# A change to a kernel

A Trainium2 kernel in raw Bass. Each change is traced through the code before it is run; then its result is given, and at the end why.

## The inputs

From the reference program:

~~~python
D_MODEL = 1024
BATCH = 1
SEQ = 512
DEPTH = 2
N_HEADS = 16
N_KV_HEADS = 2
HEAD_DIM = 64
GROUP = N_HEADS // N_KV_HEADS
ROT_DIM = HEAD_DIM // 4
ROPE_THETA = 500000.0
WINDOW = 128
BLOCK = 128
CONV_CH = D_MODEL // 2
CONV_WIDTH = 31
D_FF = -(-(8 * D_MODEL) // (3 * 256)) * 256
EPS = 1e-6
Q_W = N_HEADS * HEAD_DIM
KV_W = N_KV_HEADS * HEAD_DIM
IN_W = Q_W + 2 * KV_W + 2 * CONV_CH + 2 * D_MODEL
SPLITS = tuple(int(s) for s in np.cumsum([Q_W, KV_W, KV_W, CONV_CH, CONV_CH, D_MODEL])[:])
DEPTH_2 = 1
CHUNK = 128
RET_HEADS = 4
RET_DK = 128
RET_DV = 256
RET_QK_W = RET_HEADS * RET_DK
RET_V_W = RET_HEADS * RET_DV
SGU_GROUPS = 4
SGU_W = 1024
SGU_GW = SGU_W // SGU_GROUPS
D_FF_2 = 2816
CONV_W = 3
ROPE_BASE = 10000.0
IN_SPLITS = (RET_QK_W, RET_QK_W, RET_V_W, RET_V_W, SGU_W, SGU_W, D_MODEL, D_MODEL)
IN_W_2 = sum(IN_SPLITS)
_drawn_inputs = setup_inputs
def setup_inputs(seed=0):
    out = dict(first_inputs(seed))
    for name, value in second_inputs(seed + 1).items():
        if name != "x":
            out[name + "_2"] = value
    return out
def setup_inputs(seed=0):
    import zlib
    import numpy as np
    out = dict(_drawn_inputs(seed))
    spreads = {}
    factors = {'norm_mix': 3.009,
     'q_norm': 8.0,
     'k_norm': 8.0,
     'sinks': 18.089,
     'conv_ln_g': 3.41,
     'conv_ln_b': 3.681,
     'sgu_ln_b_2': 20.338,
     'b_spatial_2': 19.359,
     'conv_b_2': 4.06,
     'sgu_ln_g_2': 5.611,
     'g_post_mix_2': 3.79,
     'g_pre_ffn_2': 3.029,
     'g_post_ffn_2': 4.334}
    for name, (base, spread) in spreads.items():
        noise = np.random.default_rng([zlib.crc32(name.encode()), seed]).standard_normal(out[name].shape)
        drawn = base * np.exp(spread * noise) if base else spread * noise
        out[name] = __import__('jax').numpy.asarray(drawn.astype(out[name].dtype))
    for name, factor in factors.items():
        out[name] = (out[name] * factor).astype(out[name].dtype)
    return out
~~~

## The kernel

This version passes the check below. Parts that the changes do not touch are left out, as marked.

~~~python
from contextlib import ExitStack, contextmanager
import concourse.bass as bass
from concourse import mybir
import numpy as np
ALU = mybir.AluOpType
ACT = mybir.ActivationFunctionType
F32 = mybir.dt.float32
F32R = mybir.dt.float32r
P = 128
D = 1024
T = 512
KT = D // P
TB = T // P
DEPTH = 2
# ... lines 15 to 19 left out
FF = 2816
FT = FF // P
# ... lines 22 to 25 left out
DWIN = T + (TB - 1) * P
CH = 2048
# ... lines 28 to 37 left out
SILU = "silu_and_others"
L_UG, L_KV, L_QG, L_GB, L_CO, L_OUT, L_GU, L_DOWN = 4, 2, 8, 4, 2, 4, 22, 16
L_CHUNKS = L_UG + L_KV + L_QG + L_GB + L_CO + L_OUT + L_GU + L_DOWN
S_SV, S_U, S_SGU, S_RET, S_AR, S_RO, S_OUT, S_UP, S_DOWN = 4, 4, 8, 12, 4, 4, 4, 22, 11
L_MM = 58
KEPT = 12
DOWN_ORDER = tuple(range(KEPT, FT)) + tuple(range(KEPT))
S_CHUNKS = S_SV + S_U + S_SGU + S_RET + S_AR + S_RO + S_OUT + S_UP + S_DOWN
N_CHUNKS = DEPTH * L_CHUNKS + S_CHUNKS
C_ID, C_MASK = 0, 128
C_N = 384
A_QN, A_KN, A_SINK, A_CW, A_CB, A_LG, A_LB, A_GF, A_GN = 0, 1, 2, 18, 142, 146, 150, 154, 162
A_N = 170
B_GP, B_GF, B_GO, B_DL, B_G0, B_CV = 0, 8, 16, 24, 32, 40
B_N = B_CV + 8 * FT
class Loops:
# ... lines 54 to 62 left out
    def loop(self, start, end):
        key = (self.name, self.n_loops)
        self.n_loops += 1
        strides = self.strides.setdefault(key, {})
        with self.eng.Fori(start, end) as i:
            outer = {k: (c.base, c.n) for k, c in self.counts.items()}
            for k, c in self.counts.items():
                if strides.get(k, 0):
                    c.base, c.n = self.eng.snap(c.base + c.n + (i - start) * strides[k]), 0
            before = {k: c.n for k, c in self.counts.items()}
            yield i
            for k, c in self.counts.items():
                strides[k] = c.n - before.get(k, 0)
        for k, c in self.counts.items():
            base, n = outer.get(k, (0, 0))
            c.base, c.n = base, n + (end - start) * strides[k]
# ... lines 79 to 81 left out
    def up(self, by=1):
        self.n += by
        return by
    def skip(self, by=1):
        self.n += by
    def next(self, by=1):
        self.n += by
        return self.base + self.n
    def now(self, back=0):
        return self.base + (self.n - back)
def program(nc, W, X, CONST, PARL, PARS, ROPE1, ROPE2, SGT, DIST, GOUT, OUT, strides):
    with ExitStack() as ctx:
        def sb(name, shape, dt=F32):
            return ctx.enter_context(nc.sbuf_tensor(name, shape, dt))
        def phase(*tensors):
            made = []
            with ExitStack() as inner:
                for name, shape, dt in tensors:
                    made.append(inner.enter_context(nc.sbuf_tensor(name, shape, dt)))
            return made
        raw = sb("w_raw", [P, 2, CH])
        whi = sb("w_hi", [P, 2, CH], F32R)
        (wsum,) = phase(("w_sum", [P, 2, CH], F32))
        wlo = sb("w_lo", [P, 2, CH], F32R)
# ... lines 106 to 110 left out
        pars = sb("pars", [P, B_N])
        rstd = sb("rstd", [P, T])
# ... lines 113 to 115 left out
        tA = sb("tA", [P, T + 2])
        tB = sb("tB", [P, T + 2])
        tC = sb("tC", [P, T])
# ... lines 119 to 135 left out
        _, actf = phase(("act_hi_", [P, FT, T], F32R), ("act", [P, FT, T], F32))
        early = [P, 3, KT // 2, T // 2]
        erh, erl = phase(("early_hi", early, F32R), ("early_lo", early, F32R))
        _, erf = phase(("early_hi_", early, F32R), ("early", early, F32))
        (ga, y, apad, qr, _, kd, _, va, _, pr, pt, _, rope1) = phase(
            ("gate_a", [P, KT, T], F32), ("conv_y", [P, CT, T], F32), ("conv_in", [P, CT, PADW], F32),
            ("q", [P, 2, T], F32), ("q_pad", [P, 2, T], F32), ("k", [P, 2, T], F32),
            ("k_pad", [P, 2, T], F32), ("v", [P, TB, 2, 128], F32), ("v_pad", [P, TB, 4, 128], F32),
            ("probs", [P, 2, 4, 256], F32), ("probs_turned", [P, 2, 896], F32), ("probs_pad", [P, 2, 896], F32),
            ("rope1", [P, 2, T], F32))
        _, _, cvh, _, gb2, gb4, gb3, mh, ml, cvl, gb67, gb01, gb5 = phase(
# ... lines 147 to 152 left out
        (us, sv, _, _, gtab, btab, st, _, bsp, wspr) = phase(
            ("u_gelu", [P, KT, T], F32), ("sv", [P, TB, D], F32), ("sv_pad", [P, TB, D], F32),
            ("sv_pad_", [P, TB, D], F32), ("sgu_g", [P, D], F32), ("sgu_b", [P, D], F32),
            ("bn", [P, TB, 2, 6], F32), ("sgu_pad", [P, 2 * D - TB * 2 * 6], F32),
            ("sgu_bias", [P, SGU_G, P], F32), ("w_sp", [P, SGU_G, P], F32))
        _, _, _, yh, yl = phase(
# ... lines 159 to 166 left out
        _, _, dist = phase(("msgu_d", [P, KT, T], F32), ("og_d", [P, KT // 2, T], F32), ("dist", [P, 2, DWIN], F32))
        _, _, ogh, ogl, ar = phase(
# ... lines 169 to 171 left out
        def psum(name, shape):
            return ctx.enter_context(nc.psum_tensor(name, shape, F32))
        mm = [psum("mm0", [P, T]), psum("mm1", [P, T])]
# ... lines 175 to 178 left out
        def sem(name):
            return ctx.enter_context(nc.semaphore(name))
        s_x0 = sem("first_tile_loaded")
        s_xk = [sem("second_tile_loaded"), sem("third_tile_loaded"), sem("fourth_tile_loaded"),
                sem("two_tiles_loaded"), sem("x_loaded")]
        s_more = sem("first_more_loaded")
# ... lines 185 to 189 left out
        s_raw = [sem("raw_loaded0"), sem("raw_loaded1")]
# ... lines 191 to 194 left out
        s_mmf = sem("tile_taken")
        s_ms = sem("misc_ready")
        s_msf = sem("misc_taken")
        s_fn = sem("scalar_value")
        s_val = sem("vector_value")
# ... lines 200 to 233 left out
        s_do = sem("vector_own")
# ... lines 235 to 249 left out
        s_sh = sem("weight_operand_high")
        s_so = sem("weight_operand_ready")
        s_ds = sem("weight_sum_by_vector")
        s_su = sem("weight_sum_by_pool")
        s_sm = sem("strassen_product_ready")
# ... lines 255 to 262 left out
        TH = T // 2
# ... lines 264 to 274 left out
        def tile(t, m, lo=0, hi=T):
            if isinstance(m, int):
                return t[:, m, lo:hi]
            return t[:, bass.ds(m, 1), lo:hi].rearrange("p a t -> p (a t)")
# ... lines 279 to 283 left out
        OP = CH // 4
        A11, A12, A21, A22 = (slice(i * OP, (i + 1) * OP) for i in range(4))
# ... lines 286 to 293 left out
        def spot(t, n):
            return t[:, n // 4, n % 4 * OP:n % 4 * OP + OP]
        def spot_s4(p):
            return 5 + 2 * (p % 2)
        bank_x = [four[0][:, 0:TH], four[1][:, 0:TH]]
        bank_y = four[2][:, 0:TH]
        bank_z = [spf[1][:, 0:TH], spf[1][:, T:T + TH]]
        copy_1 = [tD[:, 0:TH], tD[:, TH:T]]
        copy_2 = [sq[:, 0, 0:TH], sq[:, 0, TH:T]]
        copy_5 = [tB[:, TH:T], sq[:, 1, 0:TH]]
        block = ctx.enter_context(nc.Block())
        @block.sync
        def _(e):
            L = Loops(e, "sp", strides)
            w_free, raw_q, k_in, k_turned = (L.count(s) for s in (s_w, s_qr, s_kr, s_kt))
            operands = L.count(s_so)
            def load_free(n, slot, read, cols=CH):
                e.wait_ge(s_so, read)
                e.dma_start(raw[:, slot, 0:cols],
                            W[bass.ds(n, 1), :, 0:cols].rearrange("a p c -> (a p) c")).then_inc(s_raw[slot], 16)
            def swap_pairs(dst, src):
                for to, at in ((0, 1), (1, 0)):
                    e.dma_start(dst[to:P:PAIR, :], src[at:P:PAIR, :]).then_inc(s_sw, 16)
            def swap_halves(dst, src, told):
                for to, at in ((slice(0, DK // 2), slice(DK // 2, DK)), (slice(DK // 2, DK), slice(0, DK // 2))):
                    e.dma_start(dst[to, :], src[at, :]).then_inc(told, 16)
            def load(n, slot, cols=CH):
                e.wait_ge(s_w, w_free.next())
                e.dma_start(raw[:, slot, 0:cols],
                            W[bass.ds(n, 1), :, 0:cols].rearrange("a p c -> (a p) c")).then_inc(s_raw[slot], 16)
            def stage(n0, pairs, cols=(CH, CH)):
                with L.loop(0, pairs) as i:
                    for c in range(2):
                        load(n0 + i * 2 + c, c, cols[c])
# ... lines 328 to 339 stand in the diff
            first_weights(slice(CH // 2, CH), s_rest)
            x_tiles(6, KT, s_xk[4])
            load(1, 1)
            e.dma_start(cst[:], CONST[:]).then_inc(s_cst, 16)
            with L.loop(0, DEPTH) as l:
                n = e.snap(l * L_CHUNKS)
                w_free.skip(1)
# ... lines 347 to 413 left out
            for j in range(2 * TB):
                b, cs = j // 2, slice(j % 2 * T, j % 2 * T + T)
# ... lines 416 to 419 left out
        def _(e):
# ... lines 421 to 424 left out
            made, done = L.count(s_su), L.count(s_sm)
# ... lines 426 to 449 left out
            e.memset(tC[:, 0:P], 1.0).then_inc(s_po, own.up())
            e.memset(tC[:, P:2 * P], 0.0).then_inc(s_po, own.up())
            e.wait_ge(s_po, own.now())
            for kv, r in enumerate(kv_rows):
                e.memset(tC[r, P + kv * HD:P + kv * HD + HD], 1.0).then_inc(s_po, own.up())
# ... lines 455 to 461 stand in the diff
                for c in range(QT):
                    q_scale()
# ... lines 464 to 466 left out
                    r.skip(16 * (before + extra))
                def weight_sums(a, fifth_done):
# ... lines 469 to 480 stand in the diff
                for r in raws:
                    r.skip(16 * (L_DOWN // 2))
                add_squares()
        @block.scalar
        def _(e):
            L = Loops(e, "act", strides)
            whi_out, tiles, half, taken = L.count(s_whi), L.count(s_mm), L.count(s_half), L.count(s_mmf)
            raws = [L.count(s_raw[0]), L.count(s_raw[1])]
            misc_taken, fn, val, own = L.count(s_msf), L.count(s_fn), L.count(s_val), L.count(s_ao)
            sqq, sq_out, added = L.count(s_sqq), L.count(s_sq), L.count(s_sum)
            scores, mxs, ex, turned, copied, gate = (L.count(s) for s in (s_s, s_m, s_e, s_pt, s_pc, s_ga))
            root, gel, par, r2 = L.count(s_rs), L.count(s_gel), L.count(s_par), L.count(s_r2)
            high, sums, summed = L.count(s_sh), L.count(s_ds), L.count(s_su)
            done, copies = L.count(s_sm), L.count(s_sc)
# ... lines 495 to 500 left out
            def prep(slot, cols=CH, after_half=False):
                e.wait_ge(s_raw[slot], raws[slot].next(16))
# ... lines 503 to 515 left out
            def inverse_root(src, dst, signal=None):
                e.activation(src, src, ACT.Ln).then_inc(s_ao, own.up())
                e.wait_ge(s_ao, own.now())
                told = signal or fn
# ... lines 520 to 556 left out
            def copy_turned(h):
                e.wait_ge(s_pt, turned.next())
                e.activation(pt[:, h, :], spf[h][:, 0:896], ACT.Copy).then_inc(s_pc, copied.up())
            def raw_query():
                e.wait_ge(s_mm, tiles.next())
                e.activation(sq[:, 0, :], mm[0][:], ACT.Square).then_inc(s_sqq, sqq.up())
                e.activation(ssum[:], mm[0][:], ACT.Copy, scale=parl[:, A_QN:A_QN + 1]).then_inc(s_qr, raw_q.up())
# ... lines 564 to 568 left out
            def first_hi(ks):
                for k in ks:
                    hi(xh[:, k, :], x[:, k, :], pars[:, B_G0 + k:B_G0 + k + 1])
# ... lines 572 to 577 stand in the diff
            e.wait_ge(s_x0, 32)
            first_hi((0,))
# ... lines 580 to 585 left out
            e.wait_ge(s_more, 16)
# ... lines 587 to 595 left out
            prep_rest()
            first_square(range(4, KT))
# ... lines 598 to 604 stand in the diff
                e.wait_ge(s_ao, own.now())
                e.activation(rstd[:], rstd[:], ACT.Exp, scale=-0.5).then_inc(s_fn, fn.up())
# ... lines 607 to 678 left out
                for t in range(CT):
                    e.wait_ge(s_val, val.next())
                    silu = e.activation(y[:, t, :], y[:, t, :], ACT.Silu, scale=parl[:, A_LG + t:A_LG + t + 1],
                                        bias=parl[:, A_LB + t:A_LB + t + 1])
                    if t % 2 == 0:
                        silu.then_inc(s_fn, fn.up())
                    else:
                        silu.then_inc(s_ao, own.up())
# ... lines 687 to 693 left out
                for m in range(KT):
# ... lines 695 to 697 left out
                    hi(mh[:, m, :], (tD, tB)[m % 2][:, 0:T])
                    if m % 4 == 3:
                        prep(m // 4)
                def high_of(n, src):
# ... lines 702 to 708 stand in the diff
                    e.wait_ge(s_raw[slot], raws[slot].next(16))
                def token_high(o, k, src, scale=1.0):
                    hi(token_operand(HIGH, o, k), src, scale)
                def first_weights():
                    landed(0)
                    e.wait_ge(s_mm, tiles.now())
                    high_of(0, raw[:, 0, A11])
                def first_sums():
                    for n in (1, 2):
                        e.wait_ge(s_ds, sums.next())
                        high_of_sum(n)
                    high_of(3, raw[:, 0, A12])
                for m in range(KT):
# ... lines 722 to 725 left out
                    if m == 5:
                        first_weights()
# ... lines 728 to 731 left out
                        token_high(T1, k, token_operand(SUM, T2, k), g)
                    else:
# ... lines 734 to 740 stand in the diff
                        token_high(B22, k, x[:, m, second_half], g)
                    e.wait_ge(s_sum, added.next())
                    square(x[:, m, :], m % 2)
                    if m == 5:
                        first_sums()
# ... lines 746 to 766 stand in the diff
                    landed(p % 2)
                    high_of(0, raw[:, p % 2, A11])
# ... lines 769 to 771 left out
                def silu():
                    e.wait_ge(s_val, val.next())
# ... lines 774 to 812 stand in the diff
                    e.activation(whi[:, slot, 0:HALF], raw[:, slot, 0:HALF], ACT.Copy).then_inc(s_whi, whi_out.up())
# ... lines 814 to 816 left out
                e.wait_ge(s_sm, done.now(-4))
                kept_high(0)
                kept_high(1)
                silu()
# ... lines 821 to 823 left out
                done.skip(7)
                for m in range(3, KEPT):
                    kept_high(m)
                def down(m, d, cols=HALF):
                    prep(0, min(cols, CH // 2) if cols == CH else cols, after_half=True)
                    if cols == CH:
                        prep_rest()
# ... lines 831 to 840 stand in the diff
                down(KT - 1, 1, CH)
                sum_hi()
            e.preload_act_table_set(LN_EXP)
# ... lines 844 to 859 left out
            for c in range(S_U):
                for d in range(2):
# ... lines 862 to 865 left out
                    e.activation(us[:, 2 * c + d, :], us[:, 2 * c + d, :], ACT.Gelu_apprx_tanh).then_inc(s_fn, fn.up())
            for c in range(KT // 2):
# ... lines 868 to 872 left out
                for ct in (2 * c, 2 * c + 1):
# ... lines 874 to 876 left out
                    e.activation(msgu[:, ct, :], msgu[:, ct, :], ACT.Sigmoid).then_inc(s_fn, fn.up())
# ... lines 878 to 884 stand in the diff
                    taken.skip(2)
            def decay_table(hd):
                e.wait_ge(s_val, val.next())
                e.activation(dtab[:, hd, :], dtab[:, hd, :], ACT.Exp).then_inc(s_fn, fn.up())
# ... lines 889 to 897 left out
            def head_squares():
                for d in range(2):
                    e.wait_ge(s_val, val.next())
                    e.activation(sq[:, d, :], (tC, tD)[d][:], ACT.Square).then_inc(s_fn, fn.up())
# ... lines 902 to 907 left out
            for hd in range(RH):
# ... lines 909 to 936 left out
                for m in (2 * hd, 2 * hd + 1):
                    e.activation(og[:, m, :], og[:, m, :], ACT.Silu).then_inc(s_fn, fn.up())
# ... lines 939 to 948 left out
            for m in range(2):
                e.wait_ge(s_mmf, taken.next())
                e.activation(ar[:, m, :], ar[:, m, :], ACT.Sigmoid).then_inc(s_fn, fn.up())
            def ret_gate(m, c, d):
# ... lines 953 to 957 left out
                e.wait_ge(s_mmf, taken.next())
# ... lines 959 to 965 stand in the diff
            for m in range(KT):
# ... lines 967 to 980 left out
            def new_x(m, hs, dst):
                e.wait_ge(s_val, val.next())
                hi(xh[:, m, hs], x[:, m, hs], pars[:, B_GF + m:B_GF + m + 1])
                e.activation(dst, x[:, m, hs], ACT.Square).then_inc(s_sqv, sqv.up())
# ... lines 985 to 1012 left out
            def gelu():
                taken.skip(2)
                e.wait_ge(s_val, val.next())
                e.activation(tC[:], tC[:], ACT.Gelu_apprx_tanh).then_inc(s_fn, fn.up())
# ... lines 1017 to 1022 left out
                act_high(m)
            def x_rows(b):
# ... lines 1025 to 1031 stand in the diff
            x_rows(0)
            next_weights(1)
            act_high(FT - 2)
# ... lines 1035 to 1037 left out
            act_high(FT - 1)
            e.preload_act_table_set(LN_EXP)
# ... lines 1040 to 1049 left out
        def _(e):
# ... lines 1051 to 1057 left out
            raw_q, sums, means, scale, dens = (L.count(s) for s in (s_qr, s_hs, s_hm, s_qn, s_rl))
# ... lines 1059 to 1061 left out
            highs, operands, wsums, summed = L.count(s_sh), L.count(s_so), L.count(s_ds), L.count(s_su)
            done, copies, products = L.count(s_sm), L.count(s_sc), L.count(s_sv)
# ... lines 1064 to 1099 left out
            def lo(dst, src, hi_, out=None):
                e.wait_ge(s_fn, fn.next())
                told = out or sub
# ... lines 1103 to 1152 left out
            def convolve(count):
                for t, j in taps[at[0]:at[0] + count]:
# ... lines 1155 to 1158 left out
                    else:
                        e.wait_ge(s_do, own.now(own.n - tapped[t]))
# ... lines 1161 to 1167 stand in the diff
                e.wait_ge(s_par, par.next(32))
                kraw = pr[:, 0, 0:2, :].rearrange("p a b -> p (a b)")
                krot = pr[:, 0, 2:4, :].rearrange("p a b -> p (a b)")
                vval = pr[:, 1, 0:2, :].rearrange("p a b -> p (a b)")
                def up_gate(c):
                    e.wait_ge(s_fn, fn.next())
                    e.wait_ge(s_mmf, taken.now())
                    TT(apad[:, c, LEAD:LEAD + T], tA[:, 0:T], tC[:], ALU.mult).then_inc(s_do, own.up())
# ... lines 1176 to 1361 left out
                def low_of(n, src):
                    e.wait_ge(s_sh, highs.next())
                    TT(spot(wlo, n), src, r32(spot(whi, n)), ALU.subtract).then_inc(s_so, operands.up())
                def low_of_sum(n):
                    low_of(n, spot(wsum, n))
# ... lines 1367 to 1400 left out
                TT(spot(wsum, 1), raw[:, 0, A21], raw[:, 0, A22], ALU.add).then_inc(s_ds, wsums.up())
                e.wait_ge(s_ds, wsums.now())
                TT(spot(wsum, 2), raw[:, 0, A11], spot(wsum, 1), ALU.subtract).then_inc(s_ds, wsums.up())
                e.wait_ge(s_ds, wsums.now())
                TT(tA[:, 0:T], raw[:, 0, A12], spot(wsum, 2), ALU.add).then_inc(s_ds, wsums.up())
# ... lines 1406 to 1411 left out
                TT(spot(wsum, 4), raw[:, 0, A21], raw[:, 0, A11], ALU.subtract).then_inc(s_ds, wsums.up())
                out_second(HK + 3)
                last_square()
                low_of(0, raw[:, 1, A11])
                low_of_sum(4)
# ... lines 1417 to 1434 stand in the diff
                    e.wait_ge(s_sc, copies.now(-copy))
                    TT(dst, bank, other, ALU.add).then_inc(s_sv, products.up())
# ... lines 1437 to 1448 stand in the diff
                    lo(tile(actl, m), tile(actf, m), tile(acth, m))
                def upper_takes(p, product):
                    take_product(tA[:, 0:TH], bank_y, copy_1[p % 2], product, 1)
# ... lines 1452 to 1476 stand in the diff
                take_product(tA[:, TH:T], bank_z[0], copy_2[0], 7, 3)
                copies.skip(3)
                done.skip(7)
                input_norm(tC[:])
# ... lines 1481 to 1498 stand in the diff
                prep(0, HALF)
                def kept_low(m):
                    lo(actl[:, m, :], actf[:, m, :], acth[:, m, :], kept)
                kept_low(0)
                take_product(tB[:, 0:TH], bank_x[1], copy_5[1], 5, 2)
                take_product(tA[:, TH:T], bank_z[1], copy_2[1], 6, 3)
# ... lines 1505 to 1513 stand in the diff
                for m in range(3, KEPT):
                    kept_low(m)
                def down(m, d, cols=HALF):
                    if cols == CH:
                        prep(0, CH // 2)
                        prep(0, CH, CH // 2)
# ... lines 1520 to 1533 stand in the diff
                down(KT - 1, 1, CH)
            mean_square(D, tD[:])
# ... lines 1536 to 1572 left out
            for c in range(KT // 2):
# ... lines 1574 to 1581 left out
                TT(tD[:], tB[:, 0:T], us[:, ct + 1, :], ALU.mult).then_inc(s_val, val.up())
# ... lines 1583 to 1589 left out
            e.wait_ge(s_fn, fn.next(2))
# ... lines 1591 to 1594 left out
            e.wait_ge(s_fn, fn.next())
# ... lines 1596 to 1601 left out
                step(TT(pz, pz, s2, ALU.mult))
                step(TS(pz, pz, 1.0 / odd, None, ALU.add))
# ... lines 1604 to 1610 stand in the diff
                        take(tile(msgu, m), d, tile(msgu, m))
                    prep(c)
# ... lines 1613 to 1620 left out
            def v_centre(hd, b):
                tiles.skip(1)
                e.wait_ge(s_vt, v_in.next())
                TS(values(hd, b), values(hd, b), float(DV), mv[:, b, 0:1], ALU.mult,
                   ALU.subtract).then_inc(s_vc, centred.up())
            def v_lo(hd, b):
                lo(rvl[:, b, :], values(hd, b), rvh[:, b, :])
            def turn_a(dst, src, scale):
                e.wait_ge(s_mmf, taken.now())
                STT(dst[:], src[:, 0:T], scale, rope2[:, 0, :], ALU.mult, ALU.mult).then_inc(s_do, own.up())
# ... lines 1631 to 1647 left out
            for hd in range(RH):
# ... lines 1649 to 1689 left out
                e.tensor_copy(tC[:], ob[:]).then_inc(s_val, val.up())
                e.wait_ge(s_o, o_in.next())
                e.tensor_copy(tD[:], spf[0][:, 0:T]).then_inc(s_val, val.up())
                e.wait_ge(s_fn, fn.next(2))
# ... lines 1694 to 1703 left out
            e.wait_ge(s_fn, fn.next(2))
            def ret_gate(m, c, d):
                lo(tile(ogl, m), tile(og, m), tile(ogh, m))
                take(tile(ar, m), d)
                if d:
                    prep(c)
# ... lines 1710 to 1716 stand in the diff
            for m in range(KT):
                take(tA[:, 0:T], m % 2, ar[:, m, :])
                e.wait_ge(s_mmf, taken.now())
                TT(tD[:], tA[:, 0:T], msgu[:, m, :], ALU.add).then_inc(s_val, val.up())
# ... lines 1721 to 1726 left out
            for cs, told, by in ((slice(0, CH // 2), s_oh, 1), (slice(CH // 2, CH), s_w, w_out.up())):
                TT(wo[:, 1, 1, cs], raw[:, 1, cs], r32(wo[:, 1, 0, cs]), ALU.subtract).then_inc(told, by)
            def take_half(m, hs):
                e.wait_ge(s_mm, tiles.next())
                e.tensor_copy(z[:, m, hs], four[m % 4][:, 0:TH]).then_inc(s_mmf, taken.up())
# ... lines 1732 to 1791 left out
            e.wait_ge(s_fn, fn.next())
            def take_up(src, bank):
                e.wait_ge(s_mm, tiles.next())
                TT(src[:, 1:T + 1], bank, rstd[:], ALU.mult).then_inc(s_mmf, taken.up())
# ... lines 1796 to 1800 left out
            def gated_product():
                e.wait_ge(s_do, own.now())
                e.wait_ge(s_fn, fn.next())
                TT(tD[:], tC[:], tD[:], ALU.mult).then_inc(s_val, val.up())
            def gated_conv(m, b0, c):
                take_up(tA, up_banks[c][0])
                three_taps(b0, tA, tC).then_inc(s_val, val.up())
                take_up(tB, up_banks[c][1])
                three_taps(b0 + 4, tB, tD).then_inc(s_do, own.up())
# ... lines 1810 to 1816 stand in the diff
            gated_conv(FT - 2, B_CV + 8 * (FT - 2), 0)
            take_up(tA, up_banks[1][0])
            take_up(tB, up_banks[1][1])
            three_taps(B_CV + 8 * (FT - 1), tA, tC).then_inc(s_val, val.up())
            three_taps(B_CV + 8 * (FT - 1) + 4, tB, tD).then_inc(s_do, own.up())
            gated_product()
            lo(tile(actl, FT - 1), tD[:], tile(acth, FT - 1))
# ... lines 1824 to 1826 left out
            for b, pair in enumerate(rows):
                for d, bank in enumerate(pair):
                    cs = slice(d * T, d * T + T)
# ... lines 1830 to 1833 left out
                    TT(zr[:, b, cs], bank, gout[:, cs], ALU.mult).then_inc(s_do, own.up())
                e.wait_ge(s_fn, fn.next())
                e.wait_ge(s_do, own.now())
                for d in range(2):
                    cs = slice(d * T, d * T + T)
# ... lines 1839 to 1841 left out
        def _(e):
# ... lines 1843 to 1846 left out
            probs, turned, copied, o_out = (L.count(s) for s in (s_p, s_pt, s_pc, s_o))
            means = L.count(s_hm)
            sums, k_turned, k_doubled = (L.count(s) for s in (s_hs, s_kt, s_kd))
            combos, operands, done = L.count(s_cmb), L.count(s_so), L.count(s_sm)
# ... lines 1851 to 1862 left out
            def product(bank, slot, at, hi_, lo_, ks, ready=None, first=True, last=True):
                for j, k in enumerate(ks):
                    if ready is not None:
                        told = ready[k >= KEPT] if isinstance(ready, tuple) else ready
# ... lines 1867 to 1938 left out
            def operand(n):
                e.wait_ge(s_so, operands.now(-n))
            def first_gated_pair():
# ... lines 1942 to 1959 left out
                operand(7)
                e.wait_ge(s_sc, copies.now(-3))
                times(bank_z[0], spot_s4(0), B22, False, later(5))
                combos.skip(7 * HK)
                operands.skip(7)
                copies.skip(3)
                products.skip(4)
            def gated_pair(p):
                a = p % 2
                e.wait_ge(s_sv, products.now(5))
                operand(2)
                times(bank_z[a], 1, T1, True)
                e.wait_ge(s_sv, products.now(2))
# ... lines 1973 to 1982 stand in the diff
                    e.wait_ge(s_sv, products.now(0))
                    operand(6)
                    times(bank_x[1 - a], 0, B11, True)
                e.wait_ge(s_sc, copies.now(-3))
                operand(6 if last else 7)
                times(bank_x[a], 4, T3, False)
                e.wait_ge(s_sc, copies.now(-2))
                operand(5)
                times(bank_z[a], spot_s4(p), B22, False)
                if last:
                    e.wait_ge(s_sv, products.now(-2))
                    operand(7)
                    times(bank_x[a], 6, T4, False)
                operands.skip(7)
                copies.skip(3)
                products.skip(4)
# ... lines 1999 to 2026 left out
            def weigh(s):
                if s == QT - 1:
                    e.wait_ge(s_pc, copied.next(2))
                for j in range(TB):
                    n = 2 * P if j + 1 < TB else P
                    cs = slice(256 * j, 256 * j + n)
# ... lines 2033 to 2173 left out
            def retain(hd):
# ... lines 2175 to 2187 left out
                for mb in range(TB):
                    cs = slice(mb * P, (mb + 1) * P)
# ... lines 2190 to 2196 left out
                for d, dst in ((0, ob[:]), (1, spf[0][:, 0:T])):
                    for mb in range(TB):
                        cs = slice(d * P, (d + 1) * P)
# ... lines 2200 to 2360 left out
def kernel(**inputs):
# ... lines 2362 to 2364 left out
    W = np.zeros((N_CHUNKS, P, CH), np.float32)
# ... lines 2366 to 2374 left out
        W[at[0]] = m[:, c0:c0 + 256].reshape(KT, P, 256).transpose(1, 0, 2).reshape(P, CH)
# ... lines 2376 to 2392 left out
    pars = np.zeros((P, B_N), np.float32)
# ... lines 2394 to 2442 left out
        W[at[0]] = a["w_down_2"][2 * c * P:2 * (c + 1) * P].reshape(2, P, D).transpose(1, 0, 2).reshape(P, CH)
# ... lines 2444 to 2446 left out
    pars[:, B_GF:B_GF + KT] = by_tile(a["g_pre_ffn_2"])
    pars[:, B_GO:B_GO + KT] = by_tile(a["g_post_ffn_2"])
    pars[:, B_G0:B_G0 + KT] = by_tile(a["norm_mix"][0])
    pars[:, B_DL:B_DL + 2 * RH] = np.broadcast_to(a["ret_decay_logit_2"].reshape(-1), (P, 2 * RH))
    cv = np.concatenate([a["conv_w_2"], a["conv_b_2"][None]], 0)
    pars[:, B_CV:] = cv.reshape(4, 2, FT, P).transpose(3, 2, 1, 0).reshape(P, 8 * FT)
    sgt = np.zeros((P, 2 * D + 2 * SGU_G * P), np.float32)
    sgt[:, 0:D] = np.broadcast_to(a["sgu_ln_g_2"], (P, D))
# ... lines 2455 to 2461 stand in the diff
              "output_scale": np.ascontiguousarray(np.broadcast_to(a["g_post_ffn_2"], (P, D)))}
    strides = {}
    for _ in range(2):
        nc = bacc.Bacc("TRN2", target_bir_lowering=False, num_devices=1)
        args = [nc.dram_tensor(f"in_{n}_dram", v.shape, F32, kind="ExternalInput").ap() for n, v in arrays.items()]
        args.append(nc.dram_tensor("out_0_dram", (P, TB, D), F32, kind="ExternalOutput").ap())
# ... lines 2468 to 2471 left out
~~~

## The check

Each version is built for the chip and then run in the instruction-level simulator with its race detector on. The run must end, and the outputs must be finite and agree with the reference within bounds. A version can fail by a data race, a semaphore race, a deadlock, NaN or inf, wrong values, a read of memory that it has not written, or a refusal by the build. The simulator fills memory that was never written with NaN and refuses most reads of bytes that still belong to an earlier tile.

## Change 1, to the kernel above

~~~diff
--- before.py
+++ after.py
@@ -328,12 +328,10 @@
             def first_weights(cs, landed):
                 e.dma_start(raw[:, 0, cs], W[0:1, :, cs].rearrange("a p c -> (a p) c")).then_inc(landed, 16)
             def x_tiles(a, b, landed):
-                e.dma_start(x[:, a:b, :], X[:, a:b, :]).then_inc(landed, 16)
-            e.dma_start(pars[:], PARS[:]).then_inc(s_x0, 16)
-            load(0, 0, CH // 4)
+                e.dma_start(x[:, a:b, :], X[a:b].rearrange("k p t -> p k t")).then_inc(landed, 16)
+            w_free.skip(1)
             x_tiles(0, 1, s_x0)
             x_tiles(1, 2, s_xk[0])
-            first_weights(slice(CH // 4, CH // 2), s_more)
             x_tiles(2, 3, s_xk[1])
             x_tiles(3, 4, s_xk[2])
             x_tiles(4, 6, s_xk[3])
@@ -455,7 +453,7 @@
             e.wait_ge(s_po, own.now())
             sq_in.skip(KT)
             added.skip(KT)
-            with L.loop(0, DEPTH) as l:
+            for l in range(0, DEPTH):
                 e.wait_ge(s_mmf, l * L_MM + 2)
                 L.park(s_idle)
                 e.memset(apad[:, :, 0:LEAD], 0.0).then_inc(s_zero, zero.up())
@@ -469,12 +467,16 @@
                     e.wait_ge(s_raw[a], raws[a].next(16))
                     e.wait_ge(s_sm, done.now(-fifth_done))
                     e.tensor_tensor(spot(wsum, 1), raw[:, a, A21], raw[:, a, A22], ALU.add).then_inc(s_su, made.up())
+                    e.wait_ge(s_sm, done.now(-3))
+                    e.wait_ge(s_su, made.now())
+                    e.tensor_tensor(spot(wsum, 2), raw[:, a, A11], spot(wsum, 1),
+                                    ALU.subtract).then_inc(s_su, made.up())
                     e.wait_ge(s_sm, done.now(-6))
                     e.tensor_tensor(spot(wsum, 4), raw[:, a, A21], raw[:, a, A11],
                                     ALU.subtract).then_inc(s_su, made.up())
                     done.skip(7)
                 weight_sums(1, 2)
-                with L.loop(0, L_GU // 2 - 1):
+                for _ in range(0, L_GU // 2 - 1):
                     weight_sums(0, 1)
                     weight_sums(1, 1)
                 done.skip(7)
@@ -572,6 +574,9 @@
             def first_square(ks):
                 for k in ks:
                     e.activation(ga[:, k, :], x[:, k, :], ACT.Square).then_inc(s_sq, sq_out.up())
+            e.dma_start(pars[:], PARS[:]).then_inc(s_x0, 16)
+            for cs, told in ((slice(0, CH // 4), s_raw[0]), (slice(CH // 4, CH // 2), s_more)):
+                e.dma_start(raw[:, 0, cs], W[0:1, :, cs].rearrange("a p c -> (a p) c")).then_inc(told, 16)
             e.preload_act_table_set(LN_EXP)
             e.wait_ge(s_po, 5)
             e.activation(onr[:, :, :], tC[:, 0:2 * P].rearrange("p (a b) -> p a b", a=2), ACT.Copy).then_inc(s_one, 1)
@@ -598,7 +603,7 @@
             added.skip(KT)
             prep(1)
             sum_hi()
-            with L.loop(0, DEPTH) as l:
+            for l in range(0, DEPTH):
                 e.preload_act_table_set(LN_EXP)
                 e.wait_ge(s_msf, misc_taken.next())
                 e.activation(rstd[:], ems, ACT.Ln).then_inc(s_ao, own.up())
@@ -702,7 +707,7 @@
                     e.activation(spot(whi, n), src, ACT.Copy).then_inc(s_sh, high.up())
                 def high_of_sum(n):
                     high_of(n, spot(wsum, n))
-                def copied(dst, src, product):
+                def copied_out(dst, src, product):
                     e.wait_ge(s_sm, done.now(-product))
                     e.activation(dst, src, ACT.Copy).then_inc(s_sc, copies.up())
                 def landed(slot):
@@ -734,7 +739,7 @@
                         hi(tB[:, 0:TH], x[:, m, second_half], g)
                         token_high(B21, k, x[:, m, first_half], g)
                         if m == KT - 1:
-                            copied(copy_1[0], bank_x[0], 1)
+                            copied_out(copy_1[0], bank_x[0], 1)
                         for o in (T2, T3, T4):
                             e.wait_ge(s_val, val.next())
                             token_high(o, k, token_operand(SUM, o, k))
@@ -746,21 +751,22 @@
                 landed(1)
                 high_of(0, raw[:, 1, A11])
                 e.wait_ge(s_sum, added.now(-1))
-                copied(copy_2[0], bank_x[0], 3)
+                copied_out(copy_2[0], bank_x[0], 3)
                 e.wait_ge(s_ds, sums.now(-2))
                 high_of_sum(4)
                 sum_hi()
                 high_of(5, tA[:, 0:T])
                 sums.skip(2)
-                copied(copy_5[0], bank_z[0], 2)
+                copied_out(copy_5[0], bank_z[0], 2)
                 high_of(6, raw[:, 0, A22])
                 def next_weights(p):
                     e.wait_ge(s_su, summed.next())
                     high_of_sum(1)
-                    e.wait_ge(s_ds, sums.next())
-                    high_of_sum(2)
                     e.wait_ge(s_sm, done.now(-4))
                     high_of(3, raw[:, (p + 1) % 2, A12])
+                    e.wait_ge(s_su, summed.next())
+                    high_of_sum(2)
+                    copied_out(copy_1[(p + 1) % 2], bank_x[(p + 1) % 2], 5)
                     e.wait_ge(s_ds, sums.next())
                     high_of_sum(spot_s4(p + 1))
                 def weights_beyond(p):
@@ -774,39 +780,28 @@
                     e.activation(tC[:], tA[:, 0:T], ACT.Silu).then_inc(s_fn, fn.up())
                 def gated_pair(p, m, split):
                     silu()
-                    copied(copy_5[p % 2], bank_z[p % 2], 1)
                     e.wait_ge(s_su, summed.next())
                     high_of_sum(4)
+                    copied_out(copy_5[p % 2], bank_z[p % 2], 1)
                     e.wait_ge(s_sm, done.now(-2))
                     high_of(6, raw[:, p % 2, A22])
-                    copied(copy_2[p % 2], bank_x[p % 2], 3)
                     if split:
                         act_high(m)
+                    copied_out(copy_2[p % 2], bank_x[p % 2], 3)
                     if p < FT - 1:
                         next_weights(p)
-                        copied(copy_1[(p + 1) % 2], bank_x[(p + 1) % 2], 5)
                         if p < FT - 2:
                             weights_beyond(p)
                         done.skip(7)
                 next_weights(0)
-                copied(copy_1[1], bank_x[1], 5)
                 done.skip(7)
                 e.preload_act_table_set(LN_EXP)
                 e.wait_ge(s_msf, misc_taken.next())
                 inverse_root(tC[:], rstd[:])
                 weights_beyond(0)
-                with L.loop(0, KEPT // 2) as i:
-                    e.preload_act_table_set(SILU)
-                    gated_pair(1, i * 2, False)
-                    gated_pair(2, i * 2 + 1, False)
-                with L.loop(KEPT // 2, FT // 2 - 2) as i:
-                    e.preload_act_table_set(SILU)
-                    gated_pair(1, i * 2, True)
-                    gated_pair(2, i * 2 + 1, True)
                 e.preload_act_table_set(SILU)
-                gated_pair(FT - 3, FT - 4, True)
-                gated_pair(FT - 2, FT - 3, True)
-                gated_pair(FT - 1, FT - 2, True)
+                for p in range(1, FT):
+                    gated_pair(p, p - 1, p > KEPT)
                 def prep_down(slot, product):
                     landed(slot)
                     e.wait_ge(s_sm, done.now(-product))
@@ -831,10 +826,11 @@
                     tiles.skip(1)
                     prep(1, cols)
                     e.wait_ge(s_sum, added.next())
-                    e.wait_ge(s_mmf, taken.next())
+                    taken.skip(1)
+                    e.wait_ge(s_val, val.next())
                     hi(tile(xh, m), tile(x, m), col(parl, m + A_GN))
                     square(tile(x, m), d)
-                with L.loop(0, KT // 2 - 1) as i:
+                for i in range(0, KT // 2 - 1):
                     down(i * 2, 0)
                     down(i * 2 + 1, 1)
                 down(KT - 2, 0)
@@ -878,7 +874,7 @@
             e.preload_act_table_set(LN_EXP)
             e.wait_ge(s_val, val.next())
             e.activation(sm[:, 1, :], sm[:, 0, :], ACT.Exp, scale=-1.0).then_inc(s_fn, fn.up())
-            with L.loop(0, S_SGU // 4) as i:
+            for i in range(0, S_SGU // 4):
                 for c in range(2):
                     tiles.skip(2)
                     prep(c)
@@ -959,7 +955,7 @@
                 e.activation(tile(ar, m), tile(ar, m), ACT.Sigmoid).then_inc(s_fn, fn.up())
             for d in range(2):
                 ret_gate(2 + d, 1, d)
-            with L.loop(1, S_AR // 2) as i:
+            for i in range(1, S_AR // 2):
                 for c in range(2):
                     for d in range(2):
                         ret_gate(i * 4 + (2 * c + d), c, d)
@@ -1025,7 +1021,7 @@
                 for d, bank in enumerate(rows[b]):
                     e.wait_ge(s_xt, 2 * b + d + 1)
                     e.activation(xr[:, b, d * T:d * T + T], bank, ACT.Copy).then_inc(s_xe, 1)
-            with L.loop(0, S_UP // 2 - 1) as i:
+            for i in range(0, S_UP // 2 - 1):
                 for c in range(2):
                     gated_conv(i * 2 + c, 1 - c)
             gelu()
@@ -1161,7 +1157,7 @@
                         STT(y[:, t, :], a, w, y[:, t, :], ALU.mult, ALU.add).then_inc(s_do, own.up())
                     tapped[t] = own.n
                 at[0] += count
-            with L.loop(0, DEPTH) as l:
+            for l in range(0, DEPTH):
                 input_norm(ems, zero=False)
                 at, tapped = [0], [0] * CT
                 e.wait_ge(s_zero, zero.next())
@@ -1417,18 +1413,14 @@
                 lo(ssr[:], ssum[:], sumh[:], rot)
                 low_of(5, tA[:, 0:T])
                 low_of(6, raw[:, 0, A22])
-                def sums_for_next(p):
-                    a = (p + 1) % 2
-                    e.wait_ge(s_su, summed.next())
-                    e.wait_ge(s_sm, done.now(-3))
-                    TT(spot(wsum, 2), raw[:, a, A11], spot(wsum, 1), ALU.subtract).then_inc(s_ds, wsums.up())
-                    low_of_sum(1)
-                    e.wait_ge(s_ds, wsums.now())
-                    TT(spot(wsum, spot_s4(p + 1)), raw[:, a, A12], spot(wsum, 2),
+                def fourth_sum(p):
+                    e.wait_ge(s_su, summed.next(3) - 1)
+                    TT(spot(wsum, spot_s4(p + 1)), raw[:, (p + 1) % 2, A12], spot(wsum, 2),
                        ALU.add).then_inc(s_ds, wsums.up())
                 def lows_for_next(p):
+                    low_of(3, raw[:, (p + 1) % 2, A12])
+                    fourth_sum(p)
                     low_of_sum(2)
-                    low_of(3, raw[:, (p + 1) % 2, A12])
                     low_of_sum(spot_s4(p + 1))
                 def take_product(dst, bank, other, product, copy):
                     e.wait_ge(s_sm, done.now(-product))
@@ -1437,12 +1429,9 @@
                 def scaled_gate():
                     e.wait_ge(s_sv, products.now())
                     TT(tA[:, 0:T], tA[:, 0:T], rstd[:], ALU.mult).then_inc(s_val, val.up())
-                def scaled_silu():
-                    e.wait_ge(s_fn, fn.next())
-                    TT(tC[:], tC[:], rstd[:], ALU.mult).then_inc(s_do, own.up())
-                def act_of(p, m, product, told):
+                def act_of(p, m, product, told, silu):
+                    e.wait_ge(s_fn, silu)
                     e.wait_ge(s_sm, done.now(-product))
-                    e.wait_ge(s_do, own.now())
                     TT(tile(actf, m, 0, TH), bank_x[p % 2], tC[:, 0:TH], ALU.mult).then_inc(s_sv, products.up())
                     TT(tile(actf, m, TH, T), tB[:, 0:TH], tC[:, TH:T], ALU.mult).then_inc(told.sem, told.up())
                 def act_low(m):
@@ -1452,25 +1441,23 @@
                 def lower_takes(p, products_at, beyond):
                     seventh, third = products_at
                     take_product(tB[:, 0:TH], bank_x[p % 2], copy_5[p % 2], seventh, 2)
+                    take_product(tA[:, TH:T], bank_z[p % 2], copy_2[p % 2], third, 3)
+                    scaled_gate()
                     if beyond:
                         low_of(0, raw[:, p % 2, A11])
-                    take_product(tA[:, TH:T], bank_z[p % 2], copy_2[p % 2], third, 3)
-                    scaled_gate()
                     copies.skip(3)
                     done.skip(7)
                 def gated_pair(p, m, split):
-                    scaled_silu()
-                    e.wait_ge(s_su, summed.next())
                     low_of_sum(4)
-                    act_of(p - 1, m, 2, val if split else own)
+                    act_of(p - 1, m, 2, val if split else own, fn.next())
                     low_of(6, raw[:, p % 2, A22])
-                    sums_for_next(p)
                     if split:
                         act_low(m)
+                    low_of_sum(1)
                     upper_takes(p, 4)
                     lows_for_next(p)
                     lower_takes(p, (6, 7), p < FT - 2)
-                sums_for_next(0)
+                low_of_sum(1)
                 upper_takes(0, 4)
                 lows_for_next(0)
                 take_product(tB[:, 0:TH], bank_x[0], copy_5[0], 6, 3)
@@ -1481,18 +1468,10 @@
                 L.park(s_idle)
                 scaled_gate()
                 low_of(0, raw[:, 0, A11])
-                with L.loop(0, KEPT // 2) as i:
-                    gated_pair(1, i * 2, False)
-                    gated_pair(2, i * 2 + 1, False)
-                with L.loop(KEPT // 2, FT // 2 - 2) as i:
-                    gated_pair(1, i * 2, True)
-                    gated_pair(2, i * 2 + 1, True)
-                gated_pair(FT - 3, FT - 4, True)
-                gated_pair(FT - 2, FT - 3, True)
-                scaled_silu()
-                e.wait_ge(s_su, summed.next())
+                for p in range(1, FT - 1):
+                    gated_pair(p, p - 1, p > KEPT)
                 low_of_sum(4)
-                act_of(FT - 2, FT - 2, 2, val)
+                act_of(FT - 2, FT - 2, 2, val, fn.next())
                 low_of(6, raw[:, 1, A22])
                 act_low(FT - 2)
                 upper_takes(FT - 1, 4)
@@ -1505,9 +1484,9 @@
                 copies.skip(3)
                 scaled_gate()
                 kept_low(1)
-                scaled_silu()
+                last_silu = fn.next()
                 kept_low(2)
-                act_of(FT - 1, FT - 1, 7, val)
+                act_of(FT - 1, FT - 1, 7, val, last_silu)
                 done.skip(7)
                 act_low(FT - 1)
                 prep(1, HALF)
@@ -1520,14 +1499,17 @@
                     else:
                         prep(0, cols)
                     e.wait_ge(s_mm, tiles.next())
-                    TT(tile(x, m), mm[d][:], tile(x, m), ALU.add).then_inc(s_mmf, taken.up())
+                    scaled = (tA, tB)[d][:, 0:T]
+                    TT(scaled, mm[d][:], rstd[:], ALU.mult).then_inc(s_mmf, taken.up())
+                    e.wait_ge(s_mmf, taken.now())
+                    TT(tile(x, m), scaled, tile(x, m), ALU.add).then_inc(s_val, val.up())
                     in_lo(m, col(parl, m + A_GN))
                     if cols == CH:
                         last_square()
                         prep_and_sum()
                     else:
                         prep(1, cols)
-                with L.loop(0, KT // 2 - 1) as i:
+                for i in range(0, KT // 2 - 1):
                     down(i * 2, 0)
                     down(i * 2 + 1, 1)
                 down(KT - 2, 0)
@@ -1604,7 +1586,7 @@
             step(TT(pz, pz, s1, ALU.mult))
             step(TS(tmp, logit, 0.0, None, ALU.min))
             STT(lg[:], pz, -2.0, tmp, ALU.mult, ALU.add).then_inc(s_do, own.up())
-            with L.loop(0, S_SGU // 4) as i:
+            for i in range(0, S_SGU // 4):
                 for c in range(2):
                     for d in range(2):
                         m = i * 4 + (2 * c + d)
@@ -1710,7 +1692,7 @@
                 e.wait_ge(s_fn, fn.next())
             for d in range(2):
                 ret_gate(2 + d, 1, d)
-            with L.loop(1, S_AR // 2) as i:
+            for i in range(1, S_AR // 2):
                 for c in range(2):
                     for d in range(2):
                         ret_gate(i * 4 + (2 * c + d), c, d)
@@ -1810,7 +1792,7 @@
                 gated_product()
                 prep(1 - c)
                 lo(tile(actl, m), tD[:], tile(acth, m))
-            with L.loop(0, S_UP // 2 - 1) as i:
+            for i in range(0, S_UP // 2 - 1):
                 b0 = e.snap(i * 16)
                 for c in range(2):
                     gated_conv(i * 2 + c, b0 + (B_CV + 8 * c), c)
@@ -1973,10 +1955,9 @@
                 operand(1)
                 times(bank_x[1 - a], 6, T4, False)
                 e.wait_ge(s_sc, copies.now(-1))
-                operand(3)
+                operand(4)
                 times(bank_x[a], 2, T2, False)
                 e.wait_ge(s_sv, products.now(3))
-                operand(4)
                 times(bank_y, 3, B21, True)
                 last = p == FT - 1
                 if not last:
@@ -2455,7 +2436,7 @@
     sgt[:, D:2 * D] = np.broadcast_to(a["sgu_ln_b_2"], (P, D))
     sgt[:, 2 * D:2 * D + SGU_G * P] = np.broadcast_to(a["b_spatial_2"].reshape(-1), (P, SGU_G * P))
     sgt[:, 2 * D + SGU_G * P:] = a["w_spatial_2"].transpose(2, 0, 1).reshape(P, SGU_G * P)
-    xt = np.ascontiguousarray(a["x"][0].T.reshape(KT, P, T).transpose(1, 0, 2))
+    xt = np.ascontiguousarray(a["x"][0].T.reshape(KT, P, T))
     arrays = {"w": W, "x": xt, "const": constants(), "par_l": parl, "par_s": pars,
               "rope1": by_pairs(rope_tables(500000.0, ROT, HD)), "rope2": rope_tables(10000.0, DK, DK),
               "sgu_tables": sgt, "distances": distances(),
~~~

### Trace

1. Hunks in order:
 - SP: `pars` and two slices of `raw` slot 0 leave the SP queue; `w_free.skip(1)` replaces the first load; X is read as (k,p,t).
 - Pool: layer loop unrolled; `weight_sums` gains `wsum` 2 (`s_su`); inner loop unrolled.
 - ACT: issues the moved DMAs (`s_x0`, `s_raw[0]`, `s_more`); layer loop unrolled; `copied` becomes `copied_out`; `next_weights` runs 1, 3, 2, s4 with the `copy_1` copy inside; copies shift in `gated_pair`; pair loops unrolled; `down` waits `s_val`.
 - ACT: SGU, AR and UP loops unrolled.
 - DVE: layer loop unrolled; `sums_for_next` becomes `fourth_sum`; `scaled_silu` goes; `act_of` takes the `s_fn` value; pair loops unrolled; `down` multiplies by `rstd` through tA/tB; later loops unrolled.
 - PE: `operand(4)` before slot 2, none before slot 3.
 - Host: `xt` stays (KT, P, T).

2. Startup. Does `wait_ge(s_x0, 32)` still mean both transfers? `pars` gives 16 from ACT and `x_tiles(0, 1, s_x0)` gives 16 from SP; 32 needs both. `s_raw[0]` gets its first 16 from ACT. The later printed slot loader waits `s_w`, and `skip(1)` advances that count as the removed `next()` did. The transfers share no destination bytes. The Trainium skill's DMA page says queues are not mutually ordered, and here only full sums are used. Host and device X forms agree: element (p,k,t) comes from row k*128+p.

3. Unrolling and names. ACT holds a count `copied`, used by `copy_turned`, while the old body defined a function `copied`. Would a second traced layer call `.up()` on a function? The rename to `copied_out` closes that. Other printed function names in ACT and DVE do not match counts. Local `silu` is reassigned before `def silu` in each layer. `own.now(own.n - tapped[t])` gives base + tapped[t], also right for a constant base.

4. Pair numbering. Old split began at m=12 with odd p; new p=13 gives m=12 and `p > KEPT` true. p=12 gives m=11, not split. ACT runs p=1..21, DVE p=1..20 plus the written-out tail. ACT's `p < FT - 2` and DVE's beyond flag both stop after p=19. SILU is loaded before the pairs; only Copy and Silu appear in the printed pair code, so one load serves.

5. `s_su`. Pool runs 1 + 10*2 = 21 sets of three: 63 increments. ACT takes two in `next_weights(p)`, p=0..20, and one in each following pair: 63. DVE `summed.next(3) - 1` is 2 at p=0, 32 at p=10, 62 at p=20: sums 1 and 2 of pair p+1. Sum 4 reaches DVE through ACT's high 4 and `s_sh`. `s_ds` now has one increment per next pair and one ACT `sums.next()`.

6. Is Pool's new write of `wsum` 2 ordered after its readers? It waits `done.now(-3)`. In pair p PE product 3 is `times(bank_x[a], 2, T2)`, behind `operand(4)`. DVE issues `low_of(3)`, `fourth_sum`, `low_of_sum(2)`, and the last makes that operand value. The fourth sum therefore precedes it on the FIFO Vector queue, and ACT's high 2 precedes the low through `s_sh`. For pair 0 `copy_2` uses product 3. Pool's own read of `wsum` 1 follows `wait_ge(s_su, made.now())`. Each Q7 core also owns the same partitions in both instructions.

7. Operand counts. Pair 0 with pair 1's slot 0 makes 8. Then: slot 1 = 9, slot 3 = 10, slot 2 = 11, s4 = 12, pair 2's slot 0 = 13, slot 4 = 14, slot 6 = 15. PE at p=1 has base 7: `operand(2)`=9 for slot 1; `operand(4)`=11 covers slots 2 and 3; `operand(5)`=12 for s4; `operand(6)`=13 for B11; `operand(7)`=14 for slot 4. Removing the wait before slot 3 is safe because 10 < 11. At the last pair no later slot 0 exists, and slot 4 is base+6, matching `operand(6 if last else 7)`. ACT highs 1, 3, 2, s4, 0, 4, 6 match DVE lows.

8. Can raw be reloaded while Pool reads A11 for sum 2? SP's read arguments are left out. Pool's sum 4 still follows sum 2 and still precedes low 4 and low 6, so the last raw reader, low 6, keeps count 15 for pair 1.

9. Does ACT's wait for product 5 close a cycle? At p=10 product 5 needs act of m=9, done before DVE's low 1, and operand 6 (slot 0 of pair 11), done in the preceding `lower_takes`. PE products 3 and 4 need copy 1 and the upper take of pair 9, both earlier. ACT then copies and reaches s4; DVE's `fourth_sum` needs product 4, `copy_1` and Pool, none needing high s4. No cycle. At p=0 product 5's waits are left out, but s4 of pair 1 belongs to a later pair.

10. Is high 4 early, now before the `copy_5` copy? Its `s_su` comes from Pool after `done.now(-6)` of the preceding pair, which is the slot 4 product. High 6 still follows product 2. High 2 follows product 4, later than product 3. Low 1 follows high 1, which ACT issues after product 1.

11. Copies stay numbered: `copy_1` from `next_weights`, `copy_5` second, `copy_2` third. PE waits for the third before rewriting `bank_x[a]` and the second for `bank_z[a]`. Concurrent accesses use different banks: `four[0]`/`four[1]`, and spf halves 2048 bytes apart. `s_sv` order act, upper, tB, tA is unchanged.

12. `act_of` without the `s_do` wait. tC is written by Silu and guarded by the passed `s_fn`. tB's take precedes tA's take, and `scaled_gate` waits `products.now()`, covering tB. The tail takes `last_silu` between kept lows 1 and 2, the position of the old wait, so the `s_fn` order stays.

13. Numerics. `rstd` varies by token, the free index, and the down product sums over features. Multiplying `mm[d]` by `rstd` in `down` equals scaling every act column before. Is `rstd` still this norm? The next printed write is the next layer's Ln, after `misc_taken`. Gate scaling remains in `scaled_gate`.

14. `down` ordering. `scaled` is written, then `wait_ge(s_mmf, taken.now())`, then read: by the Trainium skill's Vector page such a wait makes a same-engine read-after-write safe. The x write signals `s_val`; ACT waits it before `hi`, one for one over 8 tiles. `taken.skip(1)` preserves `s_mmf` and L_MM. tA's last Silu reader was observed through `last_silu`; copies in tB were consumed by DVE. `in_lo`'s body is left out.

15. `b0 = e.snap(i * 16)` now gets a plain integer. Whether the builder takes it is not decided by printed lines. If accepted, b0 is 0, 16, ... and `b0 + (B_CV + 8 * c)` is the right column. `park` is left out too. Other unrolled indices are integers, which `tile` handles explicitly.

16. No fault follows from the traced lines. The riskiest new access is Pool's write of `wsum` 2 against DVE's fourth-sum read; `done.now(-3)` with PE's `operand(4)` closes it. The remaining doubt is `snap` of an integer. The forecast is a pass.

Verdict before the run: it passes the check (chance of passing: 80 in 100).

### Result

The version failed with a data race.

~~~text
RaceCondition: Single-core race (core 0)
WRITE(w_lo) without proper synchronization with prior op READ(w_sum) which is Pool instruction #52, but this WRITE is only synchronized with Pool instructions through #51.
Prior Instruction I-728 :  PL TensorTensor wait:S[weight_sum_by_pool]>=1 out=[dt.float32@w_sum_set+1024:[[4096, 128], [1, 512]]] in=[dt.float32@w_raw_set+2048:[[4096, 128], [1, 512]], dt.float32@w_sum_set+512:[[4096, 128], [1, 512]]] op=AluOpType.subtract  update:S[weight_sum_by_pool]++1
Current Instruction I-5201 : DVE TensorTensor wait:S[weight_operand_high]>=9 out=[dt.float32r@w_lo_set+512:[[4096, 128], [1, 512]]] in=[dt.float32@w_sum_set+512:[[4096, 128], [1, 512]], dt.float32@w_hi_set+512:[[4096, 128], [1, 512]]] op=AluOpType.subtract  update:S[weight_operand_ready]++1
  Fi
~~~

## Trying a fix

`w_sum` comes from `phase`, which releases it before `w_lo` is allocated, so both share bytes and `low_of_sum(1)` overwrites the first sum in place. The prior instruction, I-728, is Pool's `wsum` 2 = A11 minus `wsum` 1, and reads `w_sum_set+512`. The current one, I-5201, is pair 1's low 1, operand 9, writing `w_lo_set+512` after `weight_operand_high>=9`. ACT's high 1 waited only for Pool's first sum, hence Pool #51. Moving the subtraction from DVE to Pool lost the FIFO order; the wait in `fourth_sum` comes after the overwrite. Every low 1 needs Pool's second increment first: the prologue's and those in `gated_pair`. Moving the existing wait ahead of both serves `fourth_sum` too. Low 2 already follows its DVE reader. The message is cut after "Fi".

~~~diff
--- before.py
+++ after.py
@@ -1414,6 +1414,8 @@
                 low_of(5, tA[:, 0:T])
                 low_of(6, raw[:, 0, A22])
+                def low_of_first_sum():
+                    e.wait_ge(s_su, summed.next(3) - 1)
+                    low_of_sum(1)
                 def fourth_sum(p):
-                    e.wait_ge(s_su, summed.next(3) - 1)
                     TT(spot(wsum, spot_s4(p + 1)), raw[:, (p + 1) % 2, A12], spot(wsum, 2),
                        ALU.add).then_inc(s_ds, wsums.up())
@@ -1454,9 +1456,9 @@
                     if split:
                         act_low(m)
-                    low_of_sum(1)
+                    low_of_first_sum()
                     upper_takes(p, 4)
                     lows_for_next(p)
                     lower_takes(p, (6, 7), p < FT - 2)
-                low_of_sum(1)
+                low_of_first_sum()
                 upper_takes(0, 4)
                 lows_for_next(0)
~~~

DVE now passes 2, 5, up to 62 on `s_su` before low 1, so Pool has read `wsum` 1. The count still advances 21 times by three, and `fourth_sum` stays behind the same wait. Pool's second sum needs product 3, whose printed waits need only earlier DVE work; the old `sums_for_next` waited for it at this place too, so no cycle appears. A later race hidden by this early one, perhaps in `down`, is the main risk. Chance of passing: 80 in 100.

The patched version failed with a data race.

~~~text
RaceCondition: Single-core race (core 0)
WRITE(tA) without proper synchronization with prior op READ(tA) which is DVE instruction #538, but this WRITE is only synchronized with DVE instructions through #534.
Prior Instruction I-5197 : DVE TensorTensor wait:S[weight_operand_high]>=7 out=[dt.float32r@w_lo_set+2560:[[4096, 128], [1, 512]]] in=[dt.float32@tA_set:[[514, 128], [1, 512]], dt.float32@w_hi_set+2560:[[4096, 128], [1, 512]]] op=AluOpType.subtract  update:S[weight_operand_ready]++1
Current Instruction I-5205 : DVE TensorTensor wait:S[product_copied]>=1 out=[dt.float32@tA_set:[[514, 128], [1, 256]]] in=[dt.float32@sp0_set:[[1024, 128], [1, 256]], dt.float32@tD_set:[[512, 128], [1, 256]]] op=AluOpType.add  update:S[product_taken]++1
~~~

### A second try, on top of the first

The first fault is gone: the run passes low 1 and shows a second race behind it. The prior instruction, I-5197, is DVE #538, `low_of(5, tA[:, 0:T])`, which reads tA. The current one, I-5205, is `upper_takes(0, 4)`, writing `tA[:, 0:TH]` after `product_copied>=1`. DVE has observed itself only through #534. The removed `sums_for_next(0)` waited `wsums.now()` between the two, on a newer DVE increment, and thus covered #538; the change dropped that wait. Waiting on `s_so` for low 1, issued after low 5, restores it. In each pair the same lost wait also separated DVE's reads of tB in `act_of` from the tB take; `fourth_sum` and low 2 over `wsum` 2 are likewise unseparated. A `wsums.now()` wait after `fourth_sum` mends both.

~~~diff
--- before.py
+++ after.py
@@ -1420,4 +1420,5 @@
                     TT(spot(wsum, spot_s4(p + 1)), raw[:, (p + 1) % 2, A12], spot(wsum, 2),
                        ALU.add).then_inc(s_ds, wsums.up())
+                    e.wait_ge(s_ds, wsums.now())
                 def lows_for_next(p):
                     low_of(3, raw[:, (p + 1) % 2, A12])
@@ -1461,4 +1462,5 @@
                     lower_takes(p, (6, 7), p < FT - 2)
                 low_of_first_sum()
+                e.wait_ge(s_so, operands.now())
                 upper_takes(0, 4)
                 lows_for_next(0)
~~~

Both waits name an increment that DVE has already issued, so neither can deadlock or shift a count. The first covers low 5 before tA is written; the second covers earlier DVE reads of `wsum` 2 and tB before low 2 and the tB take. Later pairs write tA only after `act_of` has seen `s_fn`, which follows `scaled_gate`. A further race in the tail or in `down`, whose helpers are partly left out, remains possible. Chance of passing: 75 in 100.

The patched version passed the check.

The run confirms that both messages are gone; nothing was run on a chip. The patch cures both faults but orders more than needed: the wait before `upper_takes(0, 4)` covers low 1, though low 5 would do. No run tested the `wsums.now()` wait after `fourth_sum` alone, and the kernel above let low 1 overwrite `wsum` 1 right behind its DVE reader without such a wait. The first try's "need only earlier DVE work" is false: product 3 of a later pair also waits `copies.now(-1)`, ACT's `copy_1`. The second try's claim that `wsums.now()` mends tB is false too: ACT forms high s4 only after it has seen `fourth_sum` on `s_ds`, and low s4 waits for that high before the tB take, so the reads of tB in `act_of` were already covered.

## Why change 1 failed

The code sets the rule: a low formed in place must follow every reader of its sum, on any engine. Before the change DVE formed sum 2 and then low 1 on its one FIFO queue, and that version passed the check.

A chip could be harmed by the first fault, depending on timing: the Trainium skill's architecture page says engines run in parallel unless a semaphore orders them.

The second rule comes from the check: a Vector write to a part of a tile needs a wait or an explicit drain that covers an earlier Vector read of the whole tile. `sums_for_next` supplied one by chance, as its wait for its own sum 2 also covered low 5. Both accesses of tA sit on the in-order Vector queue, so nothing printed shows that a chip would meet this second fault, and the last patch may only quiet the check.

The trace in hindsight. Step 6 went wrong. For Pool's read of `wsum` 1 it checked only that the data was ready (`wait_ge(s_su, made.now())`) and never asked who overwrites `wsum` 1 afterwards. Step 10 came close with "Low 1 follows high 1", but took `wlo` only as PE's operand. No step read the declarations of `wsum` and `wlo`.

In `gated_pair` low 1 follows high 1, which ACT issues after `copied_out(copy_2[p % 2], bank_x[p % 2], 3)` has waited for product 3. Pool's sum 2 waits for the same product, so the two can run close together, and the patched version makes low 1 wait for sum 2 itself.

Step 12 asked what the dropped `s_do` wait had covered, but no step asked the same of the `s_ds` wait in `sums_for_next`. At pair 0 there is no `act_of` before `upper_takes(0, 4)`, so step 12's argument does not reach tA there.

Step 16's "No fault follows" is therefore false. The `s_su` totals and the slot numbers in steps 5 and 7 recount correctly.

To carry over. When a sum moves from Vector to Pool, list its inputs as new Pool reads and find the next write to those bytes under any name, first checking which tensors a closed `phase` lets overlap; then list what each wait that went with it also covered.
